# A change to a kernel

A Trainium2 kernel in Tile for eight cores. Each change is traced through the code before it is run; then its result is given, and at the end why.

## The inputs

From the reference program:

~~~python
D_MODEL = 1024
BATCH = 1
SEQ = 256
DEPTH = 2
GRID_W = 64
CTX_LEN = 256
EPS = 1e-6
N_MOD = 9
POOL_WIDTH = 256
POOL_WINDOWS = (2, 4, 8, 16)
POOL_GROUP = POOL_WIDTH // len(POOL_WINDOWS)
HYENA_WIDTH = 256
HYENA_ORDER = 2
HYENA_EMB_DIM = 33
HYENA_FILTER_ORDER = 64
HYENA_DECAY_TARGET = 1e-2
HYENA_FAST_DECAY_PCT = 0.3
HYENA_SLOW_DECAY_PCT = 1.5
HEAD_DIM = 64
N_Q_HEADS = 8
N_KV_HEADS = 2
GQA_GROUP = N_Q_HEADS // N_KV_HEADS
ATTN_WIDTH = N_Q_HEADS * HEAD_DIM
KV_WIDTH = N_KV_HEADS * HEAD_DIM
AXIS_DIM = HEAD_DIM // 2
ROPE_THETA = 10000.0
Q_BLOCK = 128
ATTN_SCALE = HEAD_DIM ** -0.5
HYENA_OFF = POOL_WIDTH
Q_OFF = HYENA_OFF + (HYENA_ORDER + 1) * HYENA_WIDTH
K_OFF = Q_OFF + ATTN_WIDTH
V_OFF = K_OFF + KV_WIDTH
IN_WIDTH = V_OFF + KV_WIDTH
MIX_WIDTH = POOL_WIDTH + HYENA_WIDTH + ATTN_WIDTH
D_FF = 2816
kernel_name = 'hymba_pool_hyena_gqa_prefix_dit_block'
~~~

The reference program's inputs, by name, type and shape, before any split over the cores:

~~~text
x: bfloat16 [1, 256, 1024]
c: bfloat16 [1, 1024]
ctx: bfloat16 [1, 256, 1024]
c_ctx: bfloat16 [1024]
norm_g: bfloat16 [2, 3, 1024]
w_mod: bfloat16 [2, 1024, 9216]
b_mod: bfloat16 [2, 9216]
ffn_w_gate: bfloat16 [2, 2, 1024, 2816]
ffn_w_up: bfloat16 [2, 2, 1024, 2816]
ffn_w_down: bfloat16 [2, 2, 2816, 1024]
w_in: bfloat16 [2, 1024, 1792]
w_out: bfloat16 [2, 1024, 1024]
pool_w: bfloat16 [2, 4, 64, 64]
pool_scale: bfloat16 [2, 256]
hyena_conv_w: bfloat16 [2, 3, 768]
hyena_conv_b: bfloat16 [2, 768]
hyena_f_w1: bfloat16 [2, 33, 64]
hyena_f_b1: bfloat16 [2, 64]
hyena_f_w2: bfloat16 [2, 64, 64]
hyena_f_b2: bfloat16 [2, 64]
hyena_f_w3: bfloat16 [2, 64, 1024]
hyena_sin_freq: bfloat16 [2, 2, 64]
hyena_bias: bfloat16 [2, 2, 256]
q_norm_g: bfloat16 [2, 64]
k_norm_g: bfloat16 [2, 64]
~~~

## The kernel

This version passes the check below.

~~~python
import math
import numpy as np
import concourse.bass as bass
from concourse import mybir
AX = ("core_a", "core_b", "hbm")
F16 = mybir.dt.float16
F32 = mybir.dt.float32
BF = mybir.dt.bfloat16
ACTF = mybir.ActivationFunctionType
ALU = mybir.AluOpType
AXL = mybir.AxisListType
GROUPS = [list(range(8))]
D, L, NL, DFF = 1024, 256, 2, 2816
FT = (128, 128, 96)
FF = 352
def input_shard_spec():
    return {
        "ffn_w_gate": (None, None, None, AX),
        "ffn_w_up": (None, None, None, AX),
        "ffn_w_down": (None, None, AX, None),
        "w_in": (None, AX, None),
    }
def _tables():
    t = np.arange(L, dtype=np.float64)
    f = np.arange(512)
    ang = lambda fr: 2 * np.pi * np.outer(t, fr) / 512.0
    re = lambda fr: np.cos(ang(np.asarray(fr)))
    im = lambda fr: -np.sin(ang(np.asarray(fr)))
    lo, hi = np.arange(128), np.arange(128, 256)
    im0z = im(lo)
    imn0 = im0z.copy()
    imn0[:, 0] = re([256])[:, 0]
    d0 = re(lo)
    d0[:, 0] = re([256])[:, 0]
    fwd = np.concatenate([re(lo), re(hi), imn0, im(hi), d0, im0z], axis=1)
    inv = np.concatenate([re(lo), re(hi), imn0, im(hi)], axis=1).T * (2.0 / 512)
    inv[0] *= 0.5
    inv[256] *= 0.5
    f32 = np.float32
    tl = np.linspace(0.0, 1.0, L).astype(f32)[:, None]
    bands = 16
    wa = (2.0 * math.pi * np.arange(L) / L).astype(f32)
    fr = np.linspace(1e-4, bands - 1, bands).astype(f32)
    a = wa[:, None] * fr[None]
    z = np.concatenate([tl, np.cos(a), -np.sin(a)], axis=-1)
    mx, mn = math.log(1e-2) / 0.3, math.log(1e-2) / 1.5
    deltas = np.linspace(mn, mx, 256).astype(f32)
    dec = np.exp(-tl * np.abs(deltas))
    dec2 = np.stack([dec, dec], axis=1).copy()
    dec2[0, 1] = 0.0
    pm = np.zeros((4, L, L))
    ti = np.arange(L)
    for gi, win in enumerate((2, 4, 8, 16)):
        l0 = np.clip(ti - win // 2, 0, L)
        h0 = np.clip(ti - win // 2 + win, 0, L)
        for q in range(L):
            pm[gi, l0[q]:h0[q], q] = 1.0 / (h0[q] - l0[q])
            pm[gi, q, q] -= 1.0
    rows = L // 64
    row = np.repeat(np.arange(rows), 64).astype(f32)
    col = np.tile(np.arange(64), rows).astype(f32)
    invf = 1.0 / (10000.0 ** (np.arange(0, 32, 2, dtype=f32) / 32))
    ar, ac = row[:, None] * invf, col[:, None] * invf
    an = np.concatenate([ar, ar, ac, ac], axis=-1)
    cos, sin = np.cos(an).T, np.sin(an).T
    cs = np.stack([np.concatenate([cos, cos]), np.concatenate([sin, sin])], axis=1)
    rt = np.zeros((128, 128))
    for b in (0, 64):
        for i in range(16):
            rt[b + 16 + i, b + i] = -1
            rt[b + i, b + 16 + i] = 1
            rt[b + 48 + i, b + 32 + i] = -1
            rt[b + 32 + i, b + 48 + i] = 1
    blk = np.zeros((128, 128))
    blk[:64, :64] = 1
    blk[64:, 64:] = 1
    p0 = np.zeros((8, 32), np.float32)
    p0[1] = p0[4] = 1
    h = np.float16
    return dict(
        fwd=fwd.reshape(2, 128, 768).transpose(1, 0, 2).astype(h),
        inv=inv.reshape(4, 128, 256).transpose(1, 0, 2).astype(h),
        zT=z.T.astype(h),
        dec=dec2.reshape(2, 128, 2, 256).transpose(1, 0, 2, 3).astype(h),
        pm=pm.reshape(4, 2, 128, 256).transpose(0, 2, 1, 3).astype(h),
        cs=cs.astype(np.float32),
        misc=np.concatenate([np.eye(128), blk, rt], axis=1).astype(h),
        p0=p0,
    )
def kernel(tc, ins, outs):
    nc = tc.nc
    out = outs[0]
    T = {k: nc.inline_tensor(np.ascontiguousarray(v), name="tb_" + k) for k, v in _tables().items()}
    V, S, G, PE, SY = nc.vector, nc.scalar, nc.gpsimd, nc.tensor, nc.sync
    from contextlib import ExitStack
    es = ExitStack()
    with es:
        cp = es.enter_context(tc.sbuf_pool(name="const", bufs=1))
        wp = es.enter_context(tc.sbuf_pool(name="wts", bufs=1))
        ex = es.enter_context(tc.sbuf_pool(name="exch", bufs=1))
        wk = es.enter_context(tc.sbuf_pool(name="work", bufs=2))
        pgu = es.enter_context(tc.psum_pool(name="pgu", bufs=2))
        pdn = es.enter_context(tc.psum_pool(name="pdn", bufs=4))
        pms = es.enter_context(tc.psum_pool(name="pms", bufs=2))
        def warm(t, n):
            for _ in range(n):
                PE.matmul(t, onesh[:], fill[:], start=True, stop=True)
        def misc(shape, dt=F32, busy=0):
            t = pms.tile([128, 512], F32, name="ms")
            warm(t[:], busy)
            n = int(np.prod(shape[1:]))
            v = t[:shape[0], :]
            if dt != F32:
                v = v.bitcast(dt)
            v = v[:, :n]
            if len(shape) == 3:
                v = v.rearrange("p (a b) -> p a b", a=shape[1])
            if len(shape) == 4:
                v = v.rearrange("p (a b c) -> p a b c", a=shape[1], b=shape[2])
            return v
        def after(i, j, sync):
            kind = mybir.DependencyClass.Sync if sync else mybir.DependencyClass.NoSync
            tc.add_manual_dep(i.ins, j.ins.name, mybir.DependencyInfo(kind, mybir.DependencyReason.DATA), reason="order")
        flight = []
        depth = [3, 1]
        def bulk(o_, i_):
            if depth[1] == 2:
                n = o_.shape[0] // 2
                depth[1] = 1
                bulk(o_[:n], i_[:n])
                bulk(o_[n:], i_[n:])
                depth[1] = 2
                return
            d = SY.dma_start(out=o_, in_=i_)
            if len(flight) >= depth[0]:
                after(d, flight[-depth[0]], True)
            flight.append(d)
        crow = cp.tile([16, 128], BF, name="crow")
        SY.dma_start(out=crow[0:8, :], in_=ins["c"][0, :].rearrange("(k p) -> k p", p=128))
        SY.dma_start(out=crow[8:16, :], in_=ins["c_ctx"][:].rearrange("(k p) -> k p", p=128))
        mc = cp.tile([128, 384], F16, name="mc")
        S.dma_start(out=mc[:], in_=T["misc"][:])
        ident, blk1, rotT = mc[:, 0:128], mc[:, 128:256], mc[:, 256:384]
        xin = wp.tile([128, 4, D], BF, name="xin")
        S.dma_start(out=xin[:, 0:2, :], in_=ins["ctx"][0].rearrange("(a p) d -> p a d", p=128))
        grow = cp.tile([48, 128], BF, name="grow")
        S.dma_start(out=grow[:], in_=ins["norm_g"][:].rearrange("l i (k p) -> (l i k) p", p=128))
        brow = [cp.tile([72, 128], BF, name=f"brow{l}") for l in range(NL)]
        for l in range(NL):
            S.dma_start(out=brow[l][:], in_=ins["b_mod"][l].rearrange("(k p) -> k p", p=128))
        zT = cp.tile([33, 256], F16, name="zT")
        G.dma_start(out=zT[:], in_=T["zT"][:])
        w1 = cp.tile([33, 2, 64], BF, name="fw1")
        G.dma_start(out=w1[:], in_=ins["hyena_f_w1"][:].rearrange("l k c -> k l c"))
        frow = cp.tile([4, 128], BF, name="frow")
        G.dma_start(out=frow[0:1, :], in_=ins["hyena_f_b1"][:].rearrange("(a l) c -> a (l c)", a=1))
        G.dma_start(out=frow[1:2, :], in_=ins["hyena_f_b2"][:].rearrange("(a l) c -> a (l c)", a=1))
        G.dma_start(out=frow[2:4, :].rearrange("i (l c) -> i l c", l=2), in_=ins["hyena_sin_freq"][:].rearrange("l i c -> i l c"))
        w2 = cp.tile([128, 128], BF, name="fw2")
        V.memset(w2[:], 0.0)
        for l in range(NL):
            G.dma_start(out=w2[64 * l:64 * l + 64, 64 * l:64 * l + 64], in_=ins["hyena_f_w2"][l])
        pid = SY.partition_id()
        c32 = SY.snap(pid * 32)
        c64 = SY.snap(pid * 64)
        cgrp = SY.snap(pid // 2)
        wmod = {}
        def bulk1(o_, i_):
            n, depth[1] = depth[1], 1
            bulk(o_, i_)
            depth[1] = n
        def load_wmod(l, g):
            w = wp.tile([128, 8, 384], BF, name="wmod", bufs=2)
            off = SY.snap(pid * 384 + g * 3072)
            n = 2 * depth[1]
            kk = 8 // n
            for q in range(n):
                bulk1(w[:, kk * q:kk * q + kk], ins["w_mod"][l, 128 * kk * q:128 * kk * (q + 1), bass.ds(off, 384)].rearrange("(k p) c -> p k c", p=128))
            wmod[l, g] = w
        wts = {}
        def load_gu(l, i):
            wg = wp.tile([128, 8, FF], BF, name="wg", bufs=2)
            wu = wp.tile([128, 8, FF], BF, name="wu", bufs=2)
            nq = 2 * depth[1]
            kk = 8 // nq
            for w, n in ((wg, "ffn_w_gate"), (wu, "ffn_w_up")):
                for q in range(nq):
                    bulk1(w[:, kk * q:kk * q + kk], ins[n][l, i, 128 * kk * q:128 * kk * (q + 1)].rearrange("(k p) f -> p k f", p=128))
            wts[l, i] = [wg, wu]
        def load_dn(l, i):
            wd = wp.tile([128, 3, D], BF, name="wd", bufs=2)
            bulk1(wd[:, 0, :], ins["ffn_w_down"][l, i, 0:128, :])
            bulk1(wd[:, 1, :], ins["ffn_w_down"][l, i, 128:256, :])
            bulk1(wd[:96, 2, :], ins["ffn_w_down"][l, i, 256:352, :])
            wts[l, i].append(wd)
        wir = {}
        def load_win(l):
            wir[l] = wp.tile([128, 1792], BF, name="wir", bufs=1)
            for q in range(2):
                bulk1(wir[l][:, 896 * q:896 * q + 896], ins["w_in"][l][:, 896 * q:896 * q + 896])
        load_wmod(0, 0)
        load_gu(0, 0)
        bulk(xin[:, 2:4, :], ins["x"][0].rearrange("(a p) d -> p a d", p=128))
        load_dn(0, 0)
        load_win(0)
        load_wmod(0, 1)
        xown = cp.tile([64, D], BF, name="xown")
        SY.dma_start(out=xown[0:32, :], in_=ins["x"][0, bass.ds(c32, 32), :])
        SY.dma_start(out=xown[32:64, :], in_=ins["ctx"][0, bass.ds(c32, 32), :])
        w3 = cp.tile([128, 4, 32], BF, name="fw3")
        for l in range(NL):
            SY.dma_start(out=w3[64 * l:64 * l + 64], in_=ins["hyena_f_w3"][l].rearrange("k (o c) -> k o c", o=4)[:, :, bass.ds(c32, 32)])
        hb = cp.tile([1, 2, 2, 32], BF, name="hb")
        SY.dma_start(out=hb[:], in_=ins["hyena_bias"][:].rearrange("(a l) o c -> a l o c", a=1)[:, :, :, bass.ds(c32, 32)])
        dec = cp.tile([128, 2, 2, 32], F16, name="dec")
        SY.dma_start(out=dec[:], in_=T["dec"][:, :, :, bass.ds(c32, 32)])
        fwd = cp.tile([128, 2, 768], F16, name="fwd")
        bulk(fwd[:], T["fwd"][:])
        prow = cp.tile([12, 128], BF, name="prow")
        cwv = ins["hyena_conv_w"][:].rearrange("l t (j c) -> (l t) j c", j=3)
        SY.dma_start(out=prow[0:6, 32:128].rearrange("t (j c) -> t j c", j=3), in_=cwv[:, :, bass.ds(c32, 32)])
        cbv = ins["hyena_conv_b"][:].rearrange("l (j c) -> l j c", j=3)
        SY.dma_start(out=prow[6:8, 32:128].rearrange("t (j c) -> t j c", j=3), in_=cbv[:, :, bass.ds(c32, 32)])
        G.dma_start(out=prow[0:8, 0:32], in_=T["p0"][:])
        G.dma_start(out=prow[8:10, 0:64], in_=ins["q_norm_g"][:])
        G.dma_start(out=prow[8:10, 64:128], in_=ins["k_norm_g"][:])
        for hf in range(2):
            G.dma_start(out=prow[10:12, hf * 64:hf * 64 + 64], in_=ins["k_norm_g"][:])
        cs = cp.tile([128, 2, 256], F32, name="cs")
        bulk(cs[:], T["cs"][:])
        inv = cp.tile([128, 4, 256], F16, name="inv")
        bulk(inv[:], T["inv"][:])
        pmt = cp.tile([128, 2, 256], F16, name="pmt")
        SY.dma_start(out=pmt[:], in_=T["pm"][bass.ds(cgrp, 1)].rearrange("o p a t -> p (o a) t"))
        wo = wp.tile([128, 2, D], BF, name="wo")
        SY.dma_start(out=wo[32:64], in_=ins["w_out"][:, bass.ds(SY.snap(c32 + 256), 32), :].rearrange("l p d -> p l d"))
        SY.dma_start(out=wo[64:128], in_=ins["w_out"][:, bass.ds(SY.snap(c64 + 512), 64), :].rearrange("l p d -> p l d"))
        c64g = SY.snap(cgrp * 64)
        og = wp.tile([64, 2, D], BF, name="og")
        SY.dma_start(out=og[:], in_=ins["w_out"][:, bass.ds(c64g, 64), :].rearrange("l p d -> p l d"))
        pw = cp.tile([32, 2, 64], BF, name="pw")
        SY.dma_start(out=pw[:], in_=ins["pool_w"][:].rearrange("l g c d -> (g c) l d")[bass.ds(c32, 32)])
        psr = cp.tile([1, 2, 64], BF, name="psr")
        SY.dma_start(out=psr[:], in_=ins["pool_scale"][:].rearrange("(a l) c -> a l c", a=1)[:, :, bass.ds(c64g, 64)])
        depth[:] = [2, 2]
        load_wmod(0, 2)
        load_gu(0, 1)
        load_dn(0, 1)
        load_win(1)
        load_wmod(1, 0)
        load_gu(1, 0)
        load_dn(1, 0)
        load_wmod(1, 1)
        load_wmod(1, 2)
        load_gu(1, 1)
        load_dn(1, 1)
        identb = cp.tile([128, 128], BF, name="identb")
        V.tensor_copy(identb[:], ident)
        onesh = cp.tile([128, 128], F16, name="onesh")
        V.memset(onesh[:], 1.0)
        fill = cp.tile([128, 512], F16, name="fill")
        V.memset(fill[:], 1.0)
        epst = cp.tile([128, 1], F32, name="epst")
        V.memset(epst[:], 1e-6)
        a2a = {s: [ex.tile([128, 8, 256], F16, name=f"a2a{s}{i}") for i in range(1)] for s in "xc"}
        yb = {s: [ex.tile([128, 8, 256], F16, name=f"y{s}{i}") for i in range(2)] for s in "xc"}
        mdr = {(l, g): ex.tile([128, 24, 2], F32, name=f"mdr{l}{g}") for l in range(NL) for g in range(3)}
        wil = [ex.tile([128, 8, 320], BF, name=f"wil{l}") for l in range(NL)]
        fin = nc.dram_tensor("fin_gather", [8 * 32, D], BF)
        shared = [t[:] for s in "xc" for t in a2a[s] + yb[s]] + [t[:] for t in mdr.values()] + [t[:] for t in wil] + [fin[:]]
        NX = 6 + 2 + 10 + 9 + 1
        cc = es.enter_context(tc.collective(replica_groups=GROUPS, shared_outs=shared, sems=NX))
        semi = iter(cc.sems)
        def allgather(dst, src):
            sem = next(semi)
            inc = cc.remote_dma_broadcast_einops(dst, src, remote_sem=sem, repeat="R p f -> S p R f")
            cc.wait_inc(sem, 16, acquire=[dst])
        def alltoall(dst, src):
            sem = next(semi)
            cc.remote_dma_broadcast_einops(dst, src, remote_sem=sem, rearrange="R p S f -> S p R f")
            cc.wait_inc(sem, 16, acquire=[dst])
        one = cp.tile([128, 1], F32, name="one")
        V.memset(one[:], 1.0)
        def sigmoid(dst, src, n):
            r = [S.activation(dst, src, ACTF.Exp, scale=-1.0),
                 S.activation(dst, dst, ACTF.Ln, bias=one[:n]),
                 S.activation(dst, dst, ACTF.Exp, scale=-1.0)]
            return r
        pre0 = S.preload_act_table_set("natural_log_exp_and_others")
        csig = cp.tile([16, 128], F32, name="csig")
        tab6 = sigmoid(csig[:], crow[:], 16)
        after(tab6[0], pre0, False)
        csil = cp.tile([16, 128], F16, name="csil")
        V.tensor_tensor(csil[:], csig[:], crow[:], op=ALU.mult)
        def squares0(s):
            rsl = []
            for hf in (1, 0):
                ti = hf + (2 if s == "x" else 0)
                sq = wk.tile([128, D], F16, name="sq0")
                ss = cp.tile([128, 1], F32, name=f"ss0{s}{hf}")
                if hf == 0:
                    S.activation(sq[:], xin[:, ti, :], ACTF.Square, scale=1.0 / 32, accum_out=ss[:])
                else:
                    V.scalar_tensor_tensor(sq[:], xin[:, ti, :], 1.0 / 1024, xin[:, ti, :], op0=ALU.mult, op1=ALU.mult, accum_out=ss[:])
                rsl.append(ss)
            return rsl
        ss0 = {"c": squares0("c")}
        cps = misc([128, 16], F16)
        PE.transpose(cps, csil[:], ident[:16, :16])
        cT = cp.tile([128, 2, 8], F16, name="cT")
        V.tensor_copy(cT[:].rearrange("p s k -> p (s k)"), cps)
        mod = {}
        def mod_send(l, g):
            w = wmod[l, g]
            ps = misc([128, 3, 2])
            for i in range(3):
                for k in range(8):
                    PE.matmul(ps[:, i, :], w[:, k, i * 128:(i + 1) * 128], cT[:, :, k], start=(k == 0), stop=(k == 7))
            sb = wk.tile([128, 6], F32, name="modsb")
            V.tensor_copy(sb[:], ps.rearrange("p a b -> p (a b)"))
            r = mdr[l, g]
            allgather(r[:].rearrange("p (R i) s -> p R (i s)", R=8), sb[:])
        def mod_recv(l, g):
            r = mdr[l, g]
            m = cp.tile([128, 3, 8, 2], F32, name=f"mod{l}{g}")
            V.tensor_tensor(m[:].rearrange("p j m s -> p (j m) s"), r[:],
                            bT[l][:, g * 24:(g + 1) * 24].unsqueeze(2).broadcast_to([128, 24, 2]), op=ALU.add)
            a = cp.tile([128, 8, 2], F32, name=f"moda{l}{g}")
            V.scalar_tensor_tensor(a[:], m[:, 1], 1.0, gT[:, l * 3 + g, :].unsqueeze(2).broadcast_to([128, 8, 2]), op0=ALU.add, op1=ALU.mult)
            gt = cp.tile([128, 8, 2], F32, name=f"modg{l}{g}")
            G.tensor_scalar_mul(gt[:], m[:, 2], 1.0 if g == 1 else 0.5)
            mod[l, g] = (a[:], m[:, 0], gt[:])
        SI = {"x": 0, "c": 1}
        KA, KB = {}, {}
        hdn = {}
        def filter_net(i, part):
            if part == 0:
                if i == 0:
                    fps = misc([128, 4], BF)
                    PE.transpose(fps, frow[:], identb[:4, :4])
                    fT = cp.tile([128, 4], F32, name="fT")
                    V.tensor_copy(fT[:], fps)
                    hdn["T"] = fT
                fT = hdn["T"]
                ps = misc([128, 256])
                if i == 0:
                    PE.matmul(ps, w1[:].rearrange("k l c -> k (l c)"), zT[:], start=True, stop=True)
                else:
                    PE.matmul(ps, w2[:], hdn[0][:], start=True, stop=True)
                a = wk.tile([128, 256], F32, name="fa")
                V.tensor_scalar(a[:], ps, fT[:, i:i + 1], fT[:, 2 + i:3 + i], op0=ALU.add, op1=ALU.mult)
                kq = wk.tile([128, 256], F32, name="fk", bufs=1)
                V.tensor_scalar(kq[:], a[:], 1.0 / (2 * math.pi), 12582912.0, op0=ALU.mult, op1=ALU.add)
                V.tensor_scalar_add(kq[:], kq[:], -12582912.0)
                V.scalar_tensor_tensor(a[:], kq[:], -2 * math.pi, a[:], op0=ALU.mult, op1=ALU.add)
                V.tensor_scalar(a[:], a[:], 3.1415925, -3.1415925, op0=ALU.min, op1=ALU.max)
                hdn["a", i] = a
            if part == 1:
                if i == 0:
                    S.preload_act_table_set("silu_and_others")
                hn_ = cp.tile([128, 256], F16, name=f"fh{i}")
                S.activation(hn_[:], hdn["a", i][:], ACTF.Sin)
                hdn[i] = hn_
                if i == 1:
                    S.preload_act_table_set("natural_log_exp_and_others")
        pre6s = []
        t6 = S.activation
        def act6(o_, i_, f_, **kw):
            i = t6(o_, i_, f_, **kw)
            if pre6s:
                after(i, pre6s[-1], False)
            tab6.append(i)
            return i
        def prep_filter(l):
            hd = hdn[1][64 * l:64 * l + 64]
            kf = wk.tile([128, 2, 4, 32], F32, name="kf", bufs=1)
            ab = wk.tile([128, 2, 128], F16, name="kab", bufs=1)
            for tt in range(2):
                ps = misc([128, 2, 2, 32])
                PE.matmul(ps.rearrange("p a b c -> p (a b c)"), hd[:, tt * 128:(tt + 1) * 128],
                          w3[64 * l:64 * l + 64].rearrange("p a b -> p (a b)"), start=True, stop=True)
                for o in range(2):
                    V.tensor_tensor(kf[:, tt, 2 * o:2 * o + 2, :], ps[:, o], dec[:, tt], op=ALU.mult)
                S.activation(ab[:, tt, :], kf[:, tt].rearrange("p a b -> p (a b)"), ACTF.Abs)
            yield
            l1p = misc([128, 2, 2, 32])
            for tt in range(2):
                PE.matmul(l1p.rearrange("p a b c -> p (a b c)"), onesh[:], ab[:, tt, :], start=(tt == 0), stop=(tt == 1))
            l1s = wk.tile([128, 2, 32], F32, name="l1s", bufs=1)
            V.tensor_copy(l1s[:], l1p[:, :, 0, :])
            l1 = wk.tile([128, 2, 32], F32, name="l1", bufs=1)
            V.tensor_tensor(l1[:], l1p[:, :, 1, :], l1s[:], op=ALU.add)
            rl = wk.tile([128, 64], F32, name="rl", bufs=1)
            V.reciprocal(rl[:], l1[:].rearrange("p a b -> p (a b)"))
            Pt = wk.tile([128, 2, 2, 32], F16, name="Pt", bufs=1)
            Mt = wk.tile([128, 2, 2, 32], F16, name="Mt", bufs=1)
            kv = kf[:].rearrange("p t (o d) c -> p t o d c", d=2)
            for tt in range(2):
                V.tensor_tensor(Mt[:, tt], kv[:, tt, :, 0, :], kv[:, tt, :, 1, :], op=ALU.subtract)
            hl = wk.tile([1, 2, 32], F32, name="hl", bufs=1)
            V.tensor_tensor(hl[:], hb[:, l], l1[0:1], op=ALU.mult)
            V.tensor_tensor(kv[0:1, 0, :, 0, :], kv[0:1, 0, :, 0, :], hl[:], op=ALU.add)
            for tt in range(2):
                V.tensor_tensor(Pt[:, tt], kv[:, tt, :, 0, :], kv[:, tt, :, 1, :], op=ALU.add)
            yield
            ps = misc([128, 5, 64])
            for j, (src, col) in enumerate(((Pt, 0), (Pt, 1), (Pt, 4), (Mt, 5), (Mt, 3))):
                for tt in range(2):
                    PE.matmul(ps[:, j, :], fwd[:, tt, col * 128:(col + 1) * 128],
                              src[:, tt].rearrange("p a b -> p (a b)"), start=(tt == 0), stop=(tt == 1))
            ka = cp.tile([128, 2, 4, 32], F32, name=f"KA{l}")
            kb = cp.tile([128, 2, 4, 32], F32, name=f"KB{l}")
            rlv = rl[:].rearrange("p (o c) -> p o c", o=2)
            for i, j in enumerate((0, 1, 2, 1)):
                V.tensor_tensor(ka[:, :, i, :], ps[:, j, :].rearrange("p (o c) -> p o c", o=2), rlv, op=ALU.mult)
            for i, j in enumerate((3, 4)):
                V.tensor_tensor(kb[:, :, i, :], ps[:, j, :].rearrange("p (o c) -> p o c", o=2), rlv, op=ALU.mult)
            V.tensor_scalar_mul(kb[:, :, 2:4, :], kb[:, :, 0:2, :], -1.0)
            KA[l], KB[l] = ka, kb
            yield
        h = {}
        def own():
            for s, o in (("x", 0), ("c", 32)):
                ps = misc([128, 8, 32], BF)
                for m in range(8):
                    PE.transpose(ps[:, m, :], xown[o:o + 32, m * 128:(m + 1) * 128], identb[o:o + 32, o:o + 32])
                t = wk.tile([128, 8, 32], F32, name=f"h{s}")
                V.tensor_copy(t[:], ps)
                h[s] = t
        nT = {s: wp.tile([128, 8, 256], F16, name=f"nT{s}") for s in "cx"}
        def norm0(s, busy=0):
            for hf, ss in zip((1, 0), ss0[s]):
                rs = wk.tile([128, 1], F32, name="rs0")
                act6(rs[:], ss[:], ACTF.Ln, bias=epst[:])
                act6(rs[:], rs[:], ACTF.Exp, scale=-0.5)
                ti = hf + (2 if s == "x" else 0)
                n = wk.tile([128, D], F16, name="n0")
                V.tensor_scalar_mul(n[:], xin[:, ti, :], rs[:])
                pt = pdn.tile([128, 8, 128], F16, name="dn")
                warm(pt[:].rearrange("p a b -> p (a b)").bitcast(F32), busy)
                for m in range(8):
                    PE.transpose(pt[:, m, :], n[:, m * 128:(m + 1) * 128], ident)
                if True:
                    V.tensor_copy(nT[s][:, :, hf * 128:(hf + 1) * 128], pt[:])
                yield
        gcos, Rg, prm = {}, {}, {}
        def prep_params():
            ps = misc([128, 12], BF)
            PE.transpose(ps, prow[:], identb[:12, :12])
            pall = cp.tile([128, 12], F32, name="prm")
            V.tensor_copy(pall[:], ps)
            V.tensor_scalar_mul(pall[0:64, 8:10], pall[0:64, 8:10], 0.125)
            for l in range(NL):
                prm[l] = dict(w0=pall[:, 3 * l:3 * l + 1], w1=pall[:, 3 * l + 1:3 * l + 2], w2=pall[:, 3 * l + 2:3 * l + 3],
                              b=pall[:, 6 + l:7 + l], qk=pall[:, 8 + l:9 + l], kg=pall[:, 10 + l:11 + l])
                gc = cp.tile([128, 256], F32, name=f"gcos{l}")
                G.tensor_scalar_mul(gc[:], cs[:, 0, :], prm[l]["qk"])
                rg = cp.tile([128, 128], F16, name=f"Rg{l}")
                G.tensor_scalar_mul(rg[:], rotT, prm[l]["qk"])
                gcos[l], Rg[l] = gc, rg
        def prep_wout(l):
            pt = misc([64, 32], BF)
            PE.transpose(pt, pw[:, l, :], identb[:32, :32])
            sc = misc([64, 1], BF)
            PE.transpose(sc, psr[:, l, :], identb[:1, :1])
            scs = wk.tile([64, 1], F32, name="scs")
            V.tensor_copy(scs[:], sc)
            pws = wk.tile([64, 32], F16, name="pws", bufs=1)
            V.tensor_scalar_mul(pws[:], pt, scs[:])
            yield
            for hf in range(2):
                w = misc([32, 512])
                PE.matmul(w, pws[:], og[:, l, hf * 512:(hf + 1) * 512], start=True, stop=True)
                S.copy(wo[0:32, l, hf * 512:(hf + 1) * 512], w)
                yield
        def prep_win(l):
            w = wir[l]
            sd = wp.tile([128, 8, 320], BF, name="wis", bufs=1)
            for j in range(4):
                G.tensor_copy(sd[:, :, j * 32:(j + 1) * 32], w[:, j * 256:(j + 1) * 256].rearrange("p (s c) -> p s c", s=8))
            G.tensor_copy(sd[:, :, 128:192], w[:, 1024:1536].rearrange("p (s c) -> p s c", s=8))
            for kv in range(2):
                for hd in range(2):
                    c0 = 1536 + kv * 128 + hd * 64
                    G.tensor_copy(sd[:, 4 * hd:4 * hd + 4, 192 + 64 * kv:256 + 64 * kv],
                                  w[:, c0:c0 + 64].unsqueeze(1).broadcast_to([128, 4, 64]))
            alltoall(wil[l][:], sd[:])
        cnt = {"x": 0, "c": 0}
        ycnt = {"x": 0, "c": 0}
        def ffn(l, i, s, y, busy=0):
            wg, wu, wd = wts[l, i]
            act = wk.tile([128, 3, 256], F16, name=f"act{s}", bufs=1)
            for ft, fs in enumerate(FT):
                ps = pgu.tile([128, 2, 256], F32, name="gu")
                if ft == 0:
                    warm(ps[:].rearrange("p a b -> p (a b)"), busy)
                for j, w in enumerate((wg, wu)):
                    for k in range(8):
                        PE.matmul(ps[:fs, j, :], w[:, k, ft * 128:ft * 128 + fs], y(k), start=(k == 0), stop=(k == 7))
                    yield
                e = wk.tile([128, 256], F32, name="sig")
                act6(e[:fs], ps[:fs, 0, :], ACTF.Exp, scale=-1.0)
                act6(e[:fs], e[:fs], ACTF.Ln, bias=one[:fs])
                act6(e[:fs], e[:fs], ACTF.Exp, scale=-1.0)
                gu = wk.tile([128, 256], F32, name="gup")
                V.tensor_copy(gu[:fs], ps[:fs, 0, :])
                V.tensor_tensor(gu[:fs], gu[:fs], ps[:fs, 1, :], op=ALU.mult)
                V.tensor_tensor(act[:fs, ft, :], e[:fs], gu[:fs], op=ALU.mult)
                yield
            dn = [pdn.tile([128, 2, 256], F32, name="dn") for _ in range(4)]
            for part in ((0, 1), (2,)):
                for m in range(8):
                    for ft in part:
                        fs = FT[ft]
                        PE.matmul(dn[m // 2][:, m % 2, :], wd[:fs, ft, m * 128:(m + 1) * 128], act[:fs, ft, :],
                                  start=(ft == 0 and m % 2 == 0), stop=(ft == 2 and m % 2 == 1))
                    if m == 3 and part == (0, 1):
                        yield
                if part == (2,):
                    send(s, dn)
                yield
        def send(s, dn):
            snd = wk.tile([128, 8, 8, 32], F16, name=f"snd{s}", bufs=1)
            for q in range(4):
                o_ = snd[:, :, 2 * q:2 * q + 2, :].rearrange("p s m i -> p m s i")
                i_ = dn[q][:].rearrange("p m (s i) -> p m s i", s=8)
                (S.copy if q % 2 else V.tensor_copy)(o_, i_)
            dst = a2a[s][0]
            alltoall(dst[:], snd[:].rearrange("p s m i -> p s (m i)"))
            pend[s] = dst
        pend = {}
        def resid(s, l, g, g2, busy=0):
            si = SI[s]
            r = pend[s]
            t = pdn.tile([128, 512], F32, name="dn")
            warm(t[:], busy)
            ps = t[:, 0:256].rearrange("p (a b) -> p a b", a=8)
            for R in range(8):
                PE.matmul(ps.rearrange("p a b -> p (a b)"), ident, r[:, R, :], start=(R == 0), stop=(R == 7))
            gt = mod[l, g][2]
            tmp = wk.tile([128, 8, 32], F32, name=f"tmp{s}", bufs=1)
            V.tensor_tensor(tmp[:], ps, gt[:, :, si].unsqueeze(2).broadcast_to([128, 8, 32]), op=ALU.mult)
            hn = wk.tile([128, 8, 32], F32, name=f"h{s}")
            V.tensor_tensor(hn[:], h[s][:], tmp[:], op=ALU.add)
            h[s] = hn
            if g2 is None:
                return
            a = mod[g2][0]
            sq = wk.tile([128, 8, 32], F16, name=f"sq{s}", bufs=1)
            S.activation(sq[:], hn[:], ACTF.Square, scale=1.0 / 32)
            ha = wk.tile([128, 8, 32], F32, name=f"ha{s}", bufs=1)
            V.tensor_tensor(ha[:], hn[:], a[:, :, si].unsqueeze(2).broadcast_to([128, 8, 32]), op=ALU.mult)
            pre[s] = (sq, ha)
        pre = {}
        def norm(s, l, g, busy=0):
            si = SI[s]
            a, b, _ = mod[l, g]
            sq, ha = pre[s]
            ss = misc([128, 32], busy=busy)
            for m in range(8):
                PE.matmul(ss, onesh[:], sq[:, m, :], start=(m == 0), stop=(m == 7))
            rs = wk.tile([128, 32], F32, name=f"rs{s}", bufs=1)
            act6(rs[:], ss, ACTF.Ln, bias=epst[:])
            act6(rs[:], rs[:], ACTF.Exp, scale=-0.5)
            V.tensor_tensor(ha[:], ha[:], rs[:].unsqueeze(1).broadcast_to([128, 8, 32]), op=ALU.mult)
            yo = wk.tile([128, 8, 32], F16, name=f"yo{s}", bufs=1)
            V.tensor_tensor(yo[:], ha[:], b[:, :, si].unsqueeze(2).broadcast_to([128, 8, 32]), op=ALU.add)
            dst = yb[s][ycnt[s] % 2]
            ycnt[s] += 1
            allgather(dst[:], yo[:].rearrange("p m i -> p (m i)"))
            v = dst[:].rearrange("p r (m i) -> p r m i", m=8)
            return v
        qT = {s: cp.tile([128, 256], F16, name=f"qT{s}") for s in "xc"}
        kT = cp.tile([128, 512], F16, name="kT")
        vp = {s: cp.tile([128, 2, 128], F16, name=f"vp{s}") for s in "xc"}
        upad = {s: cp.tile([128, 2, 128], F16, name=f"up{s}") for s in "xc"}
        tp = {s: [cp.tile([128, 4, 128], F16, name=f"tp{s}{i}") for i in range(2)] for s in "xc"}
        gx = {s: cp.tile([128, 256], F16, name=f"gx{s}") for s in "xc"}
        for s in "xc":
            G.memset(qT[s][:], 0.0)
            G.memset(vp[s][:], 0.0)
            G.memset(upad[s][:], 0.0)
            for t in tp[s]:
                G.memset(t[:], 0.0)
            G.memset(gx[s][:], 1.0)
        G.memset(kT[:], 0.0)
        def proj(l, ps, c0, yv):
            for k in range(8):
                PE.matmul(ps, wil[l][:, k, c0:c0 + 128], yv[:, :, k, :], start=(k == 0), stop=(k == 7))
            return ps
        def qk_begin(l, s, pq, gc):
            sq = wk.tile([128, 256], F16, name="qsq", bufs=1)
            S.activation(sq[:], pq, ACTF.Square, scale=0.125)
            t = wk.tile([128, 256], F32, name="qt1")
            raw = None
            if s == "x":
                raw = wk.tile([128, 256], F16, name="qraw", bufs=1)
                S.copy(raw[:], pq)
                V.tensor_tensor(t[:], pq, gcos[l][:], op=ALU.mult)
            else:
                V.tensor_scalar_mul(t[:], pq, gc)
            return sq, t, raw
        def qk_norm(l, s, sq, t, raw):
            ss = misc([128, 256])
            PE.matmul(ss, blk1, sq[:], start=True, stop=True)
            r = wk.tile([128, 256], F32, name="qr")
            act6(r[:], ss, ACTF.Ln, bias=epst[:])
            act6(r[:], r[:], ACTF.Exp, scale=-0.5)
            if s == "x":
                rp = misc([128, 256], busy=2)
                PE.matmul(rp, Rg[l][:], raw[:], start=True, stop=True)
                t2 = wk.tile([128, 256], F32, name="qt2", bufs=1)
                V.tensor_tensor(t2[:], rp, cs[:, 1, :], op=ALU.mult)
                G.tensor_tensor(t[:], t[:], t2[:], op=ALU.add)
            return t, r
        def values(s, vs):
            pv = misc([128, 2, 128], F16)
            for tt in range(2):
                PE.transpose(pv[:, tt, :], vs[:, tt * 128:(tt + 1) * 128], ident)
            S.copy(vp[s][:, :, 64:128], pv[:, :, 64:128])
        def keys(l, s, yv):
            kv = proj(l, misc([128, 256]), 192, yv)
            vs = wk.tile([128, 256], F16, name="vs", bufs=1)
            q = qk_begin(l, s, kv, prm[l]["kg"])
            S.copy(vs[:], kv)
            yield
            t, r = qk_norm(l, s, *q)
            V.tensor_tensor(kT[0:64, 256:512], t[0:64], r[0:64], op=ALU.mult)
            values(s, vs)
            yield
        def mixer(l, s, yv, busy=0):
            p = prm[l]
            o = 0 if s == "x" else 256
            gA = pgu.tile([128, 2, 256], F32, name="gu")
            warm(gA[:].rearrange("p a b -> p (a b)"), busy)
            pA = proj(l, gA[:, 0, :], 0, yv)
            z = wk.tile([128, 256], F32, name="z1", bufs=1)
            zc = wk.tile([128, 256], F16, name="zc", bufs=1)
            S.activation(z[:], pA, ACTF.Identity, scale=p["w1"], bias=p["b"])
            yield
            pB = proj(l, pgu.tile([128, 2, 256], F32, name="gu")[:, 0, :], 128, yv)
            V.scalar_tensor_tensor(z[:, 1:256], pA[:, 0:255], p["w0"], z[:, 1:256], op0=ALU.mult, op1=ALU.add)
            V.scalar_tensor_tensor(zc[:, 0:255], pA[:, 1:256], p["w2"], z[:, 0:255], op0=ALU.mult, op1=ALU.add)
            V.tensor_copy(zc[:, 255:256], z[:, 255:256])
            q = qk_begin(l, s, pB, p["qk"])
            yield
            tps = misc([128, 2, 128], F16)
            for tt in range(2):
                PE.transpose(tps[:, tt, :], zc[:, tt * 128:(tt + 1) * 128], ident)
            vx = wk.tile([128, 2, 64], F16, name="vx")
            V.tensor_copy(vx[:], tps[:, :, 32:96])
            kv = proj(l, misc([128, 256]), 192, yv)
            S.copy(upad[s][:, :, 0:32], tps[:, :, 0:32])
            yield
            t, r = qk_norm(l, s, *q)
            vs = wk.tile([128, 256], F16, name="vs", bufs=1)
            S.copy(vs[:], kv)
            yield
            def dft(cur, t1, t2, o_):
                U = misc([128, 4, 32], busy=2)
                for i in range(4):
                    for tt in range(2):
                        PE.matmul(U[:, i, :], fwd[:, tt, i * 128:(i + 1) * 128], cur[:, tt, :], start=(tt == 0), stop=(tt == 1))
                V.tensor_tensor(t1, U, KA[l][:, o_], op=ALU.mult)
                V.tensor_tensor(t2, U, KB[l][:, o_], op=ALU.mult)
            ko, nk = (0, 4) if s == "x" else (256, 2)
            pT = wk.tile([128, 4, 256], F16, name="pT", bufs=1)
            prs = []
            def scores(qt):
                sc = pdn.tile([128, 512], F32, name="dn")[:, :nk * 128]
                PE.matmul(sc, qT[s][:, qt * 128:(qt + 1) * 128], kT[:, ko:ko + nk * 128], start=True, stop=True)
                mx = wk.tile([128, 1], F32, name="mx")
                V.tensor_reduce(mx[:], sc, axis=AXL.X, op=ALU.max, negate=True)
                pr = wk.tile([128, 512], F16, name="pr")
                sm = wk.tile([128, 1], F32, name="sm")
                act6(pr[:, :nk * 128], sc, ACTF.Exp, bias=mx[:], accum_out=sm[:])
                prs.append((pr, sm))
            def flip(qt):
                pr, sm = prs[qt]
                dg = wk.tile([128, 128], F16, name="dg")
                V.reciprocal(sm[:], sm[:])
                V.tensor_scalar_mul(dg[:], ident, sm[:])
                tp_ = pdn.tile([128, 4, 128], F32, name="dn")
                warm(tp_[:].rearrange("p a b -> p (a b)"), 3 if qt == 0 else 0)
                for kt in range(nk):
                    PE.matmul(tp_[:, kt, :], pr[:, kt * 128:(kt + 1) * 128], dg[:], start=True, stop=True)
                (S.copy if qt == 0 else V.tensor_copy)(pT[:, :nk, qt * 128:(qt + 1) * 128], tp_[:, :nk, :])
            t1 = wk.tile([128, 4, 32], F16, name="t1")[:]
            t2 = wk.tile([128, 4, 32], F16, name="t2")[:]
            dft(vx[:, :, 0:32], t1, t2, 0)
            V.tensor_tensor(kT[0:64, o:o + 256], t[64:128], r[64:128], op=ALU.mult)
            V.tensor_tensor(qT[s][0:64, :], t[0:64], r[0:64], op=ALU.mult)
            values(s, vs)
            yield
            yc = misc([128, 2, 32], busy=2)
            for tt in range(2):
                for i in range(4):
                    for tq, n in ((t1, i), (t2, (i + 2) % 4)):
                        PE.matmul(yc[:, tt, :], inv[:, i, tt * 128:(tt + 1) * 128], tq[:, n, :],
                                  start=(i == 0 and tq is t1), stop=(i == 3 and tq is t2))
            y1 = wk.tile([128, 2, 32], F16, name="y1")
            V.tensor_tensor(y1[:], yc, vx[:, :, 32:64], op=ALU.mult)
            S.copy(gx[s][32:64, :], zc[96:128, :])
            yield
            scores(0)
            dft(y1[:], tp[s][0][:, :, 32:64], tp[s][1][:, :, 32:64], 1)
            scores(1)
            yield
            mix = pgu.tile([128, 2, 256], F32, name="gu")[:, 0, :]
            for tt in range(2):
                PE.matmul(mix, upad[s][:, tt, :], pmt[:, tt, :], start=(tt == 0), stop=False)
            flip(0)
            for i in range(4):
                for tq, n in ((tp[s][0], i), (tp[s][1], (i + 2) % 4)):
                    PE.matmul(mix, tq[:, n, :], inv[:, i, :], start=False, stop=False)
            flip(1)
            yield
            for kt in range(nk):
                src = vp["x"][:, kt, :] if (s == "x" and kt < 2) else vp["c"][:, kt % 2, :]
                PE.matmul(mix, src, pT[:, kt, :], start=False, stop=(kt == nk - 1))
            dn = [pdn.tile([128, 2, 256], F32, name="dn") for _ in range(4)]
            warm(dn[0][:].rearrange("p a b -> p (a b)"), 2)
            mx_ = wk.tile([128, 256], F16, name="mixs", bufs=1)
            V.tensor_tensor(mx_[:], mix, gx[s][:], op=ALU.mult)
            yield
            for m in range(8):
                PE.matmul(dn[m // 2][:, m % 2, :], wo[:, l, m * 128:(m + 1) * 128], mx_[:], start=True, stop=True)
            send(s, dn)
            yield
        y0l = {}
        def y0(s):
            a, b, _ = mod[0, 0]
            t = nT[s]
            for k in range(8):
                a_, b_ = a[:, k, SI[s]:SI[s] + 1], b[:, k, SI[s]:SI[s] + 1]
                if k % 2:
                    S.activation(t[:, k, :], t[:, k, :], ACTF.Identity, scale=a_, bias=b_)
                else:
                    V.tensor_scalar(t[:, k, :], t[:, k, :], a_, b_, op0=ALU.mult, op1=ALU.add)
            y0l[s] = lambda k: t[:, k, :]
        def gy(v):
            return lambda k: v[:, :, k, :]
        def stream(s):
            yield from ffn(0, 0, s, y0l[s], 4 if s == "c" else 0)
            for l in range(NL):
                resid(s, l, 0, (l, 1), 3 if (l, s) == (1, "x") else 0)
                yield
                v = norm(s, l, 1)
                yield
                if l == 1 and s == "c":
                    yield from keys(l, s, v)
                    return
                yield from mixer(l, s, v, 7 if l else 0)
                resid(s, l, 1, (l, 2), 9 if l else 0)
                yield
                v = norm(s, l, 2, 5 if l else 0)
                yield
                yield from ffn(l, 1, s, gy(v), 11 if l else 0)
                resid(s, l, 2, (1, 0) if l == 0 else None, 9 if l else 0)
                yield
                if l == 0:
                    v = norm(s, 1, 0)
                    yield
                    yield from ffn(1, 0, s, gy(v))
        st = {s: stream(s) for s in "cx"}
        es.enter_context(tc.manual_schedule(engines={mybir.EngineType.PE, mybir.EngineType.DVE, mybir.EngineType.Activation, mybir.EngineType.Pool}))
        def run(prog):
            for tok in prog.split():
                s, n = tok[0], int(tok[1:])
                for _ in range(n):
                    next(gens[s], None)
        gens = {"n": norm0("c"), "m": norm0("x"), "f": prep_filter(0), "F": prep_filter(1), "w": prep_wout(0), "W": prep_wout(1)}
        gens.update(st)
        run("n1")
        mod_send(0, 0)
        run("n1")
        gps = misc([128, 48], BF)
        PE.transpose(gps, grow[:], identb[:48, :48])
        gT = cp.tile([128, 6, 8], F32, name="gT")
        V.tensor_copy(gT[:].rearrange("p i k -> p (i k)"), gps)
        bT = []
        for l in range(NL):
            bps = misc([128, 72], BF)
            PE.transpose(bps, brow[l][:], identb[:72, :72])
            b = cp.tile([128, 72], F32, name=f"bT{l}")
            V.tensor_copy(b[:], bps)
            bT.append(b)
        mod_recv(0, 0)
        y0("c")
        ss0["x"] = squares0("x")
        run("c2")
        filter_net(0, 0)
        run("c4 m1 c1 m1 c1")
        y0("x")
        prep_win(0)
        run("c3")
        filter_net(0, 1)
        mod_send(0, 1)
        run("c1")
        own()
        filter_net(1, 0)
        filter_net(1, 1)
        run("x2")
        prep_params()
        run("x1")
        mod_recv(0, 1)
        run("x1 f1 x1 w1 x1 c1 x2 f1 c1 x1 w1 x1 x1 w1")
        mod_send(0, 2)
        run("x1 f1")
        run("c2 x1 c2 x1 c2")
        mod_recv(0, 2)
        run("x1 c1 x1 c1 x1 c1 x1 c1")
        run("x3 c1 x1 c1 x2")
        run("c6 x1 c1 F1 c1 x1 c3")
        mod_send(1, 0)
        run("c1")
        prep_win(1)
        run("x2 F1 x3")
        mod_recv(1, 0)
        run("x1 c1 x2 c1 x2")
        mod_send(1, 1)
        run("x2")
        run("c2 F1 c3")
        mod_recv(1, 1)
        run("c1 x1 c2 x1 c4")
        run("x2 W1 x4 c1 x2 c1 W1 x2")
        mod_send(1, 2)
        run("x2")
        run("c1 x1 c1 W1 x1")
        mod_recv(1, 2)
        run("x10 x2 x12 x1")
        ob = wk.tile([128, 8, 32], BF, name="ob", bufs=1)
        V.tensor_copy(ob[:], h["x"][:])
        op = pdn.tile([128, D], BF, name="dn")
        for m in range(8):
            PE.transpose(op[:32, m * 128:(m + 1) * 128], ob[:, m, :], identb[:])
        os_ = wk.tile([32, D], BF, name="os", bufs=1)
        V.tensor_copy(os_[:], op[:32, :])
        fsem = next(semi)
        cc.remote_dma_broadcast_einops(fin[:], os_[:], remote_sem=fsem, repeat="R p f -> S (R p) f")
        cc.wait_inc(fsem, 16, acquire=[fin[:]])
        SY.dma_start(out=out[0], in_=fin[:])
~~~

## The check

Each version is built for the chip and then run in the instruction-level simulator with its race detector on. The run must end, and the outputs must be finite and agree with the reference within bounds. A version can fail by a data race, a semaphore race, a deadlock, NaN or inf, wrong values, a read of memory that it has not written, or a refusal by the build. The simulator fills memory that was never written with NaN and refuses most reads of bytes that still belong to an earlier tile. Tile gives a tile its slot at its first write; tiles of one tag take their slots in the order in which the code first writes them, while other ready work may be reordered; a deadlock over slots is found when the kernel is built.

## Change 1, to the kernel above

~~~diff
--- before.py
+++ after.py
@@ -266,7 +266,7 @@
         yb = {s: [ex.tile([128, 8, 256], F16, name=f"y{s}{i}") for i in range(2)] for s in "xc"}
         mdr = {(l, g): ex.tile([128, 24, 2], F32, name=f"mdr{l}{g}") for l in range(NL) for g in range(3)}
         wil = [ex.tile([128, 8, 320], BF, name=f"wil{l}") for l in range(NL)]
-        fin = nc.dram_tensor("fin_gather", [8 * 32, D], BF)
+        fin = ex.tile([128, 8, 256], BF, name="fin")
         shared = [t[:] for s in "xc" for t in a2a[s] + yb[s]] + [t[:] for t in mdr.values()] + [t[:] for t in wil] + [fin[:]]
         NX = 6 + 2 + 10 + 9 + 1
         cc = es.enter_context(tc.collective(replica_groups=GROUPS, shared_outs=shared, sems=NX))
@@ -435,7 +435,7 @@
                 act6(rs[:], rs[:], ACTF.Exp, scale=-0.5)
                 ti = hf + (2 if s == "x" else 0)
                 n = wk.tile([128, D], F16, name="n0")
-                V.tensor_scalar_mul(n[:], xin[:, ti, :], rs[:])
+                (V if s == "c" else G).tensor_scalar_mul(n[:], xin[:, ti, :], rs[:])
                 pt = pdn.tile([128, 8, 128], F16, name="dn")
                 warm(pt[:].rearrange("p a b -> p (a b)").bitcast(F32), busy)
                 for m in range(8):
@@ -540,7 +540,7 @@
             gt = mod[l, g][2]
             tmp = wk.tile([128, 8, 32], F32, name=f"tmp{s}", bufs=1)
             V.tensor_tensor(tmp[:], ps, gt[:, :, si].unsqueeze(2).broadcast_to([128, 8, 32]), op=ALU.mult)
-            hn = wk.tile([128, 8, 32], F32, name=f"h{s}")
+            hn = wk.tile([128, 8, 32], F32 if g2 is not None else BF, name=f"h{s}" if g2 is not None else "ob")
             V.tensor_tensor(hn[:], h[s][:], tmp[:], op=ALU.add)
             h[s] = hn
             if g2 is None:
@@ -750,7 +750,7 @@
                 if l == 1 and s == "c":
                     yield from keys(l, s, v)
                     return
-                yield from mixer(l, s, v, 7 if l else 0)
+                yield from mixer(l, s, v, 9 if l else 0)
                 resid(s, l, 1, (l, 2), 9 if l else 0)
                 yield
                 v = norm(s, l, 2, 5 if l else 0)
@@ -788,12 +788,11 @@
         mod_recv(0, 0)
         y0("c")
         ss0["x"] = squares0("x")
-        run("c2")
-        filter_net(0, 0)
-        run("c4 m1 c1 m1 c1")
+        run("c6 m1 c2 m1 c1")
         y0("x")
         prep_win(0)
-        run("c3")
+        filter_net(0, 0)
+        run("c2")
         filter_net(0, 1)
         mod_send(0, 1)
         run("c1")
@@ -807,36 +806,36 @@
         run("x1 f1 x1 w1 x1 c1 x2 f1 c1 x1 w1 x1 x1 w1")
         mod_send(0, 2)
         run("x1 f1")
-        run("c2 x1 c2 x1 c2")
+        run("c2 x1 c2 x1 c1")
         mod_recv(0, 2)
-        run("x1 c1 x1 c1 x1 c1 x1 c1")
-        run("x3 c1 x1 c1 x2")
-        run("c6 x1 c1 F1 c1 x1 c3")
+        run("c2 x2 c1 x1 c1 x1 c1")
+        run("x2 c1 x1 c1 x3")
+        run("c4 x1 c3 x1 F1 c4")
         mod_send(1, 0)
         run("c1")
         prep_win(1)
-        run("x2 F1 x3")
+        run("x4")
         mod_recv(1, 0)
-        run("x1 c1 x2 c1 x2")
+        run("c1 x3 c1 x1 F1 x3")
         mod_send(1, 1)
-        run("x2")
-        run("c2 F1 c3")
+        run("x1")
+        run("c4")
         mod_recv(1, 1)
-        run("c1 x1 c2 x1 c4")
-        run("x2 W1 x4 c1 x2 c1 W1 x2")
+        run("x1 c3 x1 c1 F1 c4")
+        run("x1 W1 x3 c1 x3 c1 x1 W1 x2 W1")
         mod_send(1, 2)
-        run("x2")
-        run("c1 x1 c1 W1 x1")
+        run("x1")
+        run("c1 x2 c1")
         mod_recv(1, 2)
         run("x10 x2 x12 x1")
-        ob = wk.tile([128, 8, 32], BF, name="ob", bufs=1)
-        V.tensor_copy(ob[:], h["x"][:])
-        op = pdn.tile([128, D], BF, name="dn")
+        ob = h["x"]
+        op = pdn.tile([128, 2, 128], BF, name="dn")
         for m in range(8):
-            PE.transpose(op[:32, m * 128:(m + 1) * 128], ob[:, m, :], identb[:])
-        os_ = wk.tile([32, D], BF, name="os", bufs=1)
-        V.tensor_copy(os_[:], op[:32, :])
-        fsem = next(semi)
-        cc.remote_dma_broadcast_einops(fin[:], os_[:], remote_sem=fsem, repeat="R p f -> S (R p) f")
-        cc.wait_inc(fsem, 16, acquire=[fin[:]])
-        SY.dma_start(out=out[0], in_=fin[:])
+            q = 32 * (m // 2)
+            PE.transpose(op[q:q + 32, m % 2, :], ob[:, m, :], identb[:], tile_position=(0, q))
+        os_ = wk.tile([128, 256], BF, name="os", bufs=1)
+        V.tensor_copy(os_[:], op[:].rearrange("p a b -> p (a b)"))
+        allgather(fin[:], os_[:])
+        ov = out[0].rearrange("(r i) (q f) -> q i r f", r=8, q=4)
+        for q in range(4):
+            (SY if q % 2 else S).dma_start(out=ov[q], in_=fin[32 * q:32 * q + 32])
~~~

### Trace

1. Hunks in order.
 - `fin` moves from DRAM to an `ex` SBUF tile, [128,8,256] BF, still in `shared`.
 - `norm0` multiplies on `G` for stream x.
 - `resid` with `g2 is None` allocates `hn` as BF under the name "ob", with no `bufs=1`.
 - The mixer's `busy` becomes 9 when l=1.
 - `filter_net(0, 0)` moves later.
 - The token programs of `run` are rewritten.
 - The epilogue drops `tensor_copy` to `ob`, transposes into four 32-partition strips of `op` [128,2,128], calls `allgather(fin, os_)`, and stores in four DMAs.

2. `norm0` on GpSimd: `n` (F16), `xin` (BF) and `rs` (F32 [128,1]) all lie in SBUF, so the engine's lack of a PSUM path is not touched. `n` is read afterwards by PE transposes, a cross-engine dependency that Tile tracks. Closed by `n = wk.tile(...)`, a work tile and not PSUM.

3. `busy` of 9: `warm(gA...)` writes the whole `gu` tile with `start=True` matmuls, and `proj` restarts with `start=(k == 0)` over the same bank. Two more fillers change no value.

4. Moving `filter_net(0, 0)`: its result `hdn["a", 0]` is read by `filter_net(0, 1)`. The new order is `filter_net(0, 0)`, `run("c2")`, `filter_net(0, 1)`. Stream c stands at 6+2+1+2 = 11 before part 1, and was 2+4+1+1+3 = 11 before. The next `c1` ends the FFN through `send`, whose ScalarE work is only `S.copy`. No Exp falls between the two Sin calls. Closed.

5. Does each stream still receive enough steps? Yields per generator are as follows.
 - `ffn` gives 3 per `ft` over 3 tiles, then 2 for part (0,1) and 1 for part (2,): 12.
 - `mixer` yields after z, after q, after upad, after vs, after values, after gx, after scores(1), after flip(1), after mixs and after send: 10.
 - Stream x: ffn 1–12; resid 13, norm 14, mixer 15–24, resid 25, norm 26, ffn 27–38, resid 39, norm 40, ffn 41–52. For l=1: resid 53, norm 54, mixer 55–64, resid 65, norm 66, ffn 67–78, final resid 79.

6. The old program for x: 12 steps by `run("x1 f1")`, then 2+4+6+2+5+5+2+2+10+2+2 = 42, giving 54. The last line `x10 x2 x12 x1` is 25, total 79. Each group fits exactly: mixer 10, resid and norm 2, ffn 12, final resid 1.

7. The new program for x, line by line.
 - The first 12 are unchanged.
 - `c2 x1 c2 x1 c1` reaches 14.
 - `c2 x2 c1 x1 c1 x1 c1` reaches 18.
 - `x2 c1 x1 c1 x3` reaches 24.
 - `c4 x1 c3 x1 F1 c4` reaches 26.
 - `x4` reaches 30.
 - `c1 x3 c1 x1 F1 x3` reaches 37.
 - `x1` reaches 38.
 - `x1 c3 x1 c1 F1 c4` reaches 40.
 - `x1 W1 x3 c1 x3 c1 x1 W1 x2 W1` reaches 50.
 - `x1` reaches 51.
 - `c1 x2 c1` reaches 53.
 The last line adds 25 and ends at 78. Step 79, the final `resid`, is never executed.

8. Stream c as a control: from 14 it adds 5, 5, 2, 11, 1, 2, 4, 8, 2, 2, reaching 56; the old lines also reach 56. `F` and `W` still get three each. So the miscount is in x alone.

9. Consequence. `next(gens[s], None)` stops after the FFN's `send`. The `g2 is None` branch at `name=... "ob"` is reached by no call, since stream c returns after `keys`. `h["x"]` is still the F32 tile from `resid("x", 1, 1, (1, 2))`. The epilogue takes `ob = h["x"]` with no cast, then runs `PE.transpose(op[q:q + 32, m % 2, :], ob[:, m, :], identb[:], tile_position=(0, q))`. That is an F32 input, a BF identity and a BF output. The Trainium skill's PSUM page says that a transpose writes the input dtype uncast, so an F32 input cannot give a BF output. An F32 operand also meets a BF one in a single matmul. A builder check is the expected end. Should it be accepted, the last FFN's residual is missing from the output, which makes the values wrong.

10. Is there room for `fin`? Bytes per partition, rounded to 32:
 - `const`: 37056.
 - `wts`: 8192+12288+11264+11264+12288+3584+4096+4096+8192+5120 = 80384.
 - `exch` before: 8192+16384+1152+10240 = 35968, and 40064 with `fin`.
 - `work` before: about 58240. `os` falls from 2048 to 512. If "ob" reserved its two slots it would rise from 512 to 1024, but since its branch is not reached, no "ob" is created and the 512 go. So `work` is 56192.
 The total was 211648 and becomes 213696. The Trainium skill's SBUF page gives about 208 KiB usable, 212992 bytes, after the descriptor scratch. The new total is about 700 bytes above that, while the old one fits. With the approximate limit this is a second likely refusal, of the same kind.

11. Remaining epilogue. Strip q=32·(m//2) takes values 0, 32, 64, 96, legal column positions. Feature m·128+p equals (m//2)·256+(m%2)·128+p, so `os_[32q+i, f]` agrees with `"(r i) (q f) -> q i r f"`. `allgather` takes the 28th semaphore in place of `fsem`, so `NX` still holds. The stores read `fin` after `wait_inc` with `acquire=[dst]`. The layout itself closes.

12. Weighing. The missing x step is certain on every schedule, since it is decided while the program is traced. It leaves an F32 tile in a BF transpose, which the build should refuse; the space total points the same way. Wrong values are the fallback if both are tolerated. The forecast is a refusal by the build.

Verdict before the run: the build refuses it (chance of passing: 3 in 100).

### Result

The version was refused by the build.

~~~text
AssertionError: matmul: lhsT has dtype dt.float32 and rhs dt.bfloat16; when either input is float32 or float32r both must have the same dtype (the compiler back end fails NEFF generation with NCC_IBIR034 "Mixing of 32-bit and non-32-bit Matmult inputs not supported"); tensor_copy one operand into a tile of the other's dtype
~~~

## Trying a fix

Steps 7 and 9 found it: stream x gets 78 of 79 steps, so `ob = h["x"]` is the `dt.float32` lhsT beside the `dt.bfloat16` rhs `identb`. The missing x step is restored; one `sq0` buffer covers step 10's space total, raised by "ob".

~~~diff
--- before.py
+++ after.py
@@ -297,5 +297,5 @@
             for hf in (1, 0):
                 ti = hf + (2 if s == "x" else 0)
-                sq = wk.tile([128, D], F16, name="sq0")
+                sq = wk.tile([128, D], F16, name="sq0", bufs=1)
                 ss = cp.tile([128, 1], F32, name=f"ss0{s}{hf}")
                 if hf == 0:
@@ -826,5 +826,5 @@
         mod_send(1, 2)
         run("x1")
-        run("c1 x2 c1")
+        run("c1 x2 c1 x1")
         mod_recv(1, 2)
         run("x10 x2 x12 x1")
~~~

Stream x reaches 54 before the last line and 79 after it, so the final `resid` makes the BF tile "ob" that the transpose reads. Norm x again follows the last step of `keys`. "ob" raises step 10's total to 214720; one `sq0` slot, whose values nobody reads, lowers it to 212672, below about 212,800. The remaining risks are the tight space limit and the four-strip transpose, which the first error hid. Chance of passing: 84 in 100.

The patched version passed the check.

The pass confirms that the 79th x step cures the refusal; the patched version was not run on a chip. It does not show whether the single `sq0` slot was needed, since the step was not tried alone and the space limit is approximate. That slot adds order: each `sq0` write waits for the one before it. By the step counts alone the step could also go before `mod_send(1, 2)`. The change is otherwise kept whole.

## Why change 1 failed

The deciding rule comes from the message: when either matmul input is float32, both must have the same dtype, and a PE transpose is built as a matmul. Before the change, `V.tensor_copy(ob[:], h["x"][:])` met this rule with a cast whatever dtype `h["x"]` had, and the programs of that version also traced the last `resid`. The change moved the cast into that call, so the dtype came to rest on the step count.

On a chip. The build refuses this version, so no program exists and nothing reaches a chip.

The trace in hindsight. The forecast was right. Step 7, ending "Step 79, the final `resid`, is never executed", decided it, and step 9 followed it to the mixed dtypes.

The result settles that the builder checks the dtype pair. It does not settle step 10's space doubt: 213696 bytes against about 212,800, about 900 over, was not what the message reports. The patched version does not have that excess by the same sum: "ob" adds 1024 and one `sq0` slot fewer removes 2048, giving 212672. Step 10 rested on an approximate limit, and no run tested the larger total by itself.

To carry over. When a change rewrites hand-counted `run` programs of generators, recount every generator's steps to its end, because nothing in `run` checks that a generator has ended, so a shortfall passes in silence, and the default in `next(gens[s], None)` lets an excess pass too; then check which tile, with which dtype, a name such as `h["x"]` holds at its last use.
